# A change to a kernel

A Trainium2 kernel in Tile. Each change is traced through the code before it is run; then its result is given, and at the end why.

## The inputs

From the reference program:

~~~python
D_MODEL = 1024
BATCH = 1
SEQ = 512
DEPTH = 2
DEC_BATCH = 1
DEC_SEQ = 64
PAST_LEN = 512
CHUNK = 64
Q_BLOCK = 128
N_AB_LAYERS = (DEPTH + 1) // 2
N_SB_LAYERS = DEPTH // 2
N_SUB = 3
DN_HEADS = 8
DN_DK = 64
DN_DV = 64
DN_WIDTH = DN_HEADS * DN_DK
DN_CONV = 4
SC_WIDTH = D_MODEL // 2
SC_CONV = 3
AB_PROJ = 3 * DN_WIDTH + DN_HEADS * DN_DV + 2 * DN_HEADS + 3 * SC_WIDTH
AB_OUT = DN_HEADS * DN_DV + SC_WIDTH
SB_HEADS = 16
SB_DH = D_MODEL // SB_HEADS
SB_WIDTH = SB_HEADS * SB_DH
D_FF = 2816
NORM_EPS = 1e-6
kernel_name = 'hybrid_gdn_shortconv_stickbreak_stream_step'
~~~

The reference program's inputs, by name, type and shape:

~~~text
x_prompt: float32 [1, 512, 1024]
x_sample: float32 [1, 64, 1024]
c_prompt: float32 [1, 1024]
c_sample: float32 [1, 1024]
state_delta: float32 [1, 1, 8, 64, 64]
state_qkv_conv: float32 [1, 1, 3, 1536]
state_sconv: float32 [1, 1, 2, 512]
cache_k: float32 [1, 1, 16, 512, 64]
cache_v: float32 [1, 1, 16, 512, 64]
norm_g: float32 [2, 3, 1024]
ada_w: float32 [2, 1024, 9216]
ada_b: float32 [2, 9216]
ff_w_in: float32 [2, 2, 1024, 5632]
ff_w_out: float32 [2, 2, 2816, 1024]
ab_w_in: float32 [1, 1024, 3600]
ab_conv_qkv: float32 [1, 4, 1536]
dn_A_log: float32 [1, 8]
dn_dt_bias: float32 [1, 8]
dn_norm_g: float32 [1, 64]
sc_conv: float32 [1, 3, 512]
ab_w_out: float32 [1, 1024, 1024]
sb_w_qkv: float32 [1, 1024, 3072]
sb_w_out: float32 [1, 1024, 1024]
final_g: float32 [1024]
~~~

## The kernel

This version passes the check below. Parts that the changes do not touch are left out, as marked.

~~~python
from contextlib import ExitStack
import concourse.bass as bass
import concourse.tile as tile
from concourse import mybir
from concourse._compat import with_exitstack
import concourse._compat as _compat
def _warn_once_fixed(msg, *args, **kwargs):
    kwargs.pop("level", None)
    pass
_compat.warn_once_per_call_stack = _warn_once_fixed
_compat.log.warn_once_per_call_stack = _warn_once_fixed
try:
# ... lines 13 to 21 left out
OP = mybir.AluOpType
AX = mybir.AxisListType
P = 128
NT = 576
NPR = 512
HALF = ((0, 288), (288, 576))
# ... lines 28 to 33 left out
RAW = 582
# ... lines 35 to 38 left out
LOV = ((),())
# ... lines 40 to 89 left out
    return sum(len(t[2]) for t in gr)
# ... lines 91 to 168 left out
        ps = any(str(x.space) == bass.MemoryType.PSUM for x in ins + [out])
# ... lines 170 to 190 left out
    def __init__(self, model, pool, bufs=1):
        self.m, self.pool, self.bufs = model, pool, bufs
    def tile(self, shape, dt, name, bufs=None):
        kw = {"bufs": bufs} if bufs else {}
        t = self.pool.tile(shape, dt, name=name, **kw)
        self.m.alloc((id(self), name), bufs or self.bufs, t.tensor.name)
        return t
    def free(self, name, bufs=None):
# ... lines 199 to 203 left out
        _, kt, r = at
        half = r.start // 288
        return self.t[:, half, kt % 2, kt // 2, r.start - 288 * half:r.stop - 288 * half]
class Sched:
# ... lines 208 to 214 left out
    def spawn(self, gen, at=0.0, low=False):
# ... lines 216 to 235 left out
    def finish(self, t):
        self.until(lambda: t[2])
    def until(self, done):
        while not done():
            u = min(self.tasks, key=lambda v: v[0])
            self.m.t["PE"] = max(self.clock, u[0], self.room())
            self._step(u)
@with_exitstack
def encoder_step(ctx: ExitStack, tc: tile.TileContext, a, o):
    nc = tc.nc
    M = Model()
    pairs = plan()
    grans, offs, off = [], {}, 0
    for i, pr in enumerate(pairs):
# ... lines 250 to 254 left out
    wst = Ring(M, ctx.enter_context(tc.tile_pool(name="wst", bufs=3)), 3)
    wsp = Ring(M, ctx.enter_context(tc.tile_pool(name="wsp", bufs=4)), 4)
    psum = Ring(M, ctx.enter_context(tc.tile_pool(name="psum", bufs=4, space=bass.MemoryType.PSUM)), 4)
    S = Sched(M, lambda: psum.free("a"))
    dram = Ring(M, ctx.enter_context(tc.tile_pool(name="dram", bufs=2, space=bass.MemoryType.DRAM)), 2)
    ctx.enter_context(tc.manual_schedule())
    V, A, G, T = (Eng(M, n, e) for n, e in (("DVE", nc.vector), ("ACT", nc.scalar), ("POOL", nc.gpsimd),
# ... lines 262 to 264 left out
        outs, ins = ([x] if hasattr(x.tensor, "bufs") else [] for x in (out, in_))
# ... lines 266 to 270 left out
    x = base.tile([P, 8, NT], F32, name="x")
# ... lines 272 to 281 left out
    ident, Ule, Lgt, Ulb, Lgb, vis = (cm[:, i, :] for i in range(6))
    sm = {}
    c0 = 0
    for n, sh in SMALL:
# ... lines 286 to 288 left out
        v = small[:, c0:c0 + k]
        if len(sh) == 2:
            v = v.rearrange("p (a b) -> p a b", b=sh[1])
        if len(sh) == 3:
            v = v.rearrange("p (a b c) -> p a b c", b=sh[1], c=sh[2])
        sm[n] = v
# ... lines 295 to 300 stand in the diff
        if nxt[0] < len(grans):
            i, g = grans[nxt[0]]
            nxt[0] += 1
            n = blocks(pairs[i][g]) * P
            t = wst.tile([P, 1024], F32, name="stage")
            st[i, g] = t
            dma(t[:, :n], bass.AP(tensor=a["w"].tensor, offset=a["w"].offset + offs[i, g],
                                                ap=[[n, P], [1, n]]))
    def seven(i):
        return i < len(pairs) and pairs[i][0][0][2] == EVEN_ODD
    S2M = [False]
    ss = {}
    spool = [None]
    HB = 4 * P
    def w_split(i, src, E=V, by_dma=False):
        n = Model.size(src)
        if n == HB:
            h, l = (wsp.tile([P, HB], F32R, name=m, bufs=1) for m in ("wh3", "wl3"))
# ... lines 319 to 331 stand in the diff
        if n in (1, 3):
            ss[i, n] = spool[0].tile([P, 1152], F32, name="ss", bufs=2)[:, :1024]
        x1, x2 = ss[i, 1], ss.get((i, 3))
        if n == 1:
            V.tensor_sub(x1[:, HB:], a21, a22)
        if n == 2:
            V.tensor_sub(x1[:, :HB], x1[:, HB:], a11)
        if n == 3:
            V.tensor_sub(x2[:, :HB], a11, a21)
        if n == 4:
# ... lines 342 to 376 stand in the diff
            w_dma()
    pos = [0]
    def dense(evacs, ks=None, inter=False, mid=None):
        evacs = evacs if isinstance(evacs, (list, tuple)) else [evacs]
        i0, n = pos[0], len(evacs)
        pos[0] += n
        wts = [None] * n
        for half, (t0, t1) in enumerate(HALF):
            if half == 1 and mid:
                mid()
            for q in range(n):
                i = i0 + q
                tiles = [t for gr in pairs[i] for t in gr]
                if half == 0:
                    wts[q] = wt.pop(i)
                if n == 1:
                    w_prep(i + 1, half)
                elif half == q and not inter:
# ... lines 395 to 399 left out
                def mm(g, k):
                    b = g * len(pairs[i]) // len(tiles)
                    wh, wl = wts[q][b]
                    c = (nk * (g - b * len(pairs[i][0])) + k) * P
                    kt = (ks or tiles[g][2])[k]
                    f, l = k == 0, k == nk - 1
                    H, L = (XH, XL) if ks is None else SRC
# ... lines 407 to 410 left out
                    T.matmul(ps[g], wh[:, c:c + P], H[:, kt, t0:t1], start=f, stop=False)
                    T.matmul(ps[g], wh[:, c:c + P], L[:, kt, t0:t1], start=False, stop=False)
                    T.matmul(ps[g], wl[:, c:c + P], H[:, kt, t0:t1], start=False, stop=l)
# ... lines 414 to 425 left out
    TH, TL = {}, {}
    def dense7(evac):
        i = pos[0]
        pos[0] += 1
        nxt7 = seven(i + 1)
        h0, h1 = slice(0, 288), slice(288, 576)
# ... lines 432 to 435 left out
        order = (("P1", 0, x11), ("P2", 0, x21), ("P6", 1, t(2)), ("P5", 1, t(1)), ("P7", 2, t(3)), ("P3", 2, x22),
                 ("P4", 3, t(4)))
        bank = {}
        for n, (name, u, xf) in enumerate(order):
            b = {"P2": "b", "P5": "c", "P3": "c"}.get(name, "a")
# ... lines 441 to 443 left out
            c0 = HB if name in ("P2", "P5", "P3") else 0
            for k in range(4):
                c = c0 + k * P
                H, L = xf(k)
                f, e = k == 0 and name in ("P1", "P2", "P5"), k == 3
                kw = {"skip_group_check": True}
                T.matmul(bank[b], wh[:, c:c + P], H, start=f, stop=False, **kw)
                T.matmul(bank[b], wh[:, c:c + P], L, start=False, stop=False, **kw)
                T.matmul(bank[b], wl[:, c:c + P], H, start=False, stop=e, **kw)
                S.tick()
            evac(name, bank[b])
# ... lines 455 to 472 stand in the diff
        nc.gpsimd.dma_start(out, in_, accum_op=OP.add)
        M.issue("POOL", [out], [in_], 1000.0)
        M.t["ACC"] = max(M.t["ACC"], M.t["POOL"] + 1300.0) + 4.0 * P * Model.size(out) / 130.0
        M.mark([out], [in_], M.t["ACC"] + 700.0, "POOL")
    def t_task(pool, ready):
# ... lines 478 to 481 left out
        def parts(n, t):
            A.activation(TH[0][:, n], t, AF.Copy)
            V.tensor_sub(TL[0][:, n], t, TH[0][:, n].bitcast(F32))
        t1, t4 = (TL[0][:, n].bitcast(F32) for n in (0, 3))
        for n, t, par in ((0, t1, 0), (3, t4, 1)):
            A.activation(TL[0][:, n], H(par, 0), AF.Copy)
            acc_dma(t, L(par, 0))
        while not ready():
            yield S.clock + 500.0
        t3, t2 = (pool.tile([P, 1152], F32, name="ss", bufs=2).rearrange("p (k t) -> p k t", t=288) for _ in range(2))
        V.tensor_add(t3, H(0, 1), L(0, 1))
        V.tensor_add(t2, H(1, 1), L(1, 1))
        yield M.ready(t1, t2, t3)
        acc_dma(t1, t3)
        acc_dma(t3, t2)
        acc_dma(t2, t1)
        acc_dma(t4, t2)
# ... lines 499 to 502 left out
        parts(0, t1)
        yield M.ready(t4) + 2000.0
        parts(3, t4)
    def dense_first(evacs, feed):
        pos[0] = 2
        ps = {}
        def mm(q, kt):
            for half, (t0, t1) in enumerate(HALF):
                for g in range(2):
# ... lines 512 to 515 left out
                    T.matmul(ps[q, g, half], wh[:, c:c + P], XH[:, kt, t0:t1], start=kt == 0, stop=False)
                    T.matmul(ps[q, g, half], wh[:, c:c + P], XL[:, kt, t0:t1], start=False, stop=False)
                    T.matmul(ps[q, g, half], wl[:, c:c + P], XH[:, kt, t0:t1], start=False, stop=kt == 7)
        for step in FIRST.split():
            if step[0] == "f":
                feed(int(step[1]))
            elif step == "s":
                feed.scales[0](1)
            elif step == "t":
                feed.scales[1]()
                feed.scales[2](1)
            else:
                q, kt = int(step[0]), int(step[1])
                mm(q, kt)
                if kt == 7:
                    wt.pop(q)
# ... lines 532 to 538 left out
    def rsqrt(v, y, t):
        V.tensor_scalar(y.bitcast(I32), v.bitcast(I32), -0.5, float(0x5F1FFFF9), op0=OP.mult, op1=OP.add)
        d = 3.17e-7
        for c1, c2 in ((0.703952253 * 2.38924456, -0.703952253), (1.5 * (1 + d), -0.5 * (1 + d))):
# ... lines 543 to 546 left out
    def stats(pool, m, half, E=G):
        t0, t1 = HALF[half]
# ... lines 549 to 560 left out
        ps = psum.tile([P, 6], F32, name="a")[:96, :n]
# ... lines 562 to 574 left out
    def norm(pool, half, out):
# ... lines 576 to 580 left out
        late = []
        for kt in range(8):
# ... lines 583 to 588 left out
    def modulated(pool, l, s, dsh=DSH):
        def out(kt, half, r):
            t0 = HALF[half][0]
# ... lines 592 to 603 left out
            E = V if kt in LOV[half] else G
# ... lines 605 to 608 left out
        for t0, t1 in HALF:
# ... lines 610 to 612 left out
    def residual(l, s, m, half, ps):
        S.until(lambda: (l, s * 3 + 2) in made)
        t0 = HALF[half][0]
        for c0, c1, g in GROUPS[half]:
# ... lines 617 to 619 left out
    def ada_dma(pool, todo, bufs):
        if todo:
            l, n = todo.pop(0)
            aw[l, n] = pool.tile([P, D], F32, name="aw", bufs=bufs)
            dma(aw[l, n], a["ada"][l, n])
    def ada_tile(pool, cb, l, j, kt):
        w = aw.pop((l, j * 8 + kt))
# ... lines 627 to 630 left out
    made = set()
    def ada_end(l, j, k0=0, n=8):
        if k0 + n == 8:
            made.add((l, j))
        m = mod[:, l, j, k0:k0 + n]
        b = sm["ada_b"][:, l, j * 8 + k0:j * 8 + k0 + n].unsqueeze(2).to_broadcast([P, n, 2])
        V.tensor_add(m, m, b)
        s, kind = divmod(j, 3)
        if kind == 1:
            gn = sm["norm_g"][:, l * 3 + s, k0:k0 + n].unsqueeze(2).to_broadcast([P, n, 2])
            V.scalar_tensor_tensor(m, m, 1.0, gn, op0=OP.add, op1=OP.mult)
# ... lines 642 to 644 left out
    def ada_task(pool, todo, every, bufs=2):
# ... lines 646 to 659 left out
    def last_pairs(pool, l, s, ks, out):
        task = {}
        def mk(ms):
            def evac(g, half, ps):
                residual(l, s, ms[g], half, ps)
                stats(pool, ms[g], half)
                if ms[g] == 7:
                    task[half] = S.spawn(norm_task(half))
            return evac
# ... lines 669 to 677 left out
    def start_sub(task, evacs, after=None):
# ... lines 679 to 682 left out
        if after:
            after()
        dense(evacs, inter=True, mid=mid)
    def ffn(l, s, pool, task, out):
        spool[0] = pool
        tt = []
        late = {}
        def evac7(jj):
            g, up = {}, {}
# ... lines 692 to 726 stand in the diff
                if step == "P3":
                    V.tensor_sub(up[1], up[0], up[1])
                    V.tensor_sub(g[1], ps, g[1])
                if step == "P4":
                    A.activation(g[1], g[1], AF.Silu)
                    products(ps)
            return evac
        for ci, (j0, nj) in enumerate(CHUNKS):
            HH = pool.tile([P, 8, NT], F32R, name="HH")
            HL = pool.tile([P, 8, NT], F32R, name="HL")
            for jj in range(nj):
                gate = {}
                def evac(g, half, ps, jj=jj, gate=gate):
                    t0, t1 = HALF[half]
                    if g == 0:
# ... lines 742 to 748 stand in the diff
                if ci == 0 and jj == 0:
                    ev0 = evac
                elif ci == 0 and jj == 1:
                    if callable(task):
                        dense_first([ev0, evac], task)
                        tt.append(S.spawn(t_task(pool, lambda: True)))
                    else:
                        start_sub(task, [ev0, evac], lambda: tt.append(S.spawn(t_task(pool, lambda: task[1][2]))))
                elif seven(pos[0]):
                    dense7(evac7(jj))
                else:
                    if seven(pos[0] + 1):
                        S.finish(tt.pop())
                    dense(evac)
# ... lines 763 to 769 left out
    def mixer0(pool, task, npool):
        sy = pool.tile([P, 8, NT], F32, name="sy")
# ... lines 772 to 775 left out
        A.activation(LgtR, Lgt, AF.Copy)
        A.activation(LgbR, Lgb, AF.Copy)
# ... lines 778 to 784 left out
        def ab_task(ab):
            yield M.ready(ab[:64, 0:NT])
            pt = psum.tile([P, 5, 64], F32, name="a")
            for u in range(5):
                c = u * P
                if u < 4:
                    T.transpose(pt[:, u, :], ab[:64, c:c + P], ident[:64, :64])
                else:
                    for h in range(2):
                        T.matmul(pt[h * 64:h * 64 + 64, u, :], ab[:64, c:c + 64], ident[:64, :64], start=True, stop=True)
# ... lines 795 to 801 left out
            A.activation(e, na, AF.Exp, scale=-1.0)
            xa = pool.tile([P, 8], F32, name="xa")
            A.activation(xa, sm["A_log"], AF.Exp)
            V.tensor_scalar(s1, e, 2.0, None, op0=OP.add)
# ... lines 806 to 809 left out
            for k in (13, 11, 9, 7, 5, 3):
                V.scalar_tensor_tensor(q, q, 1.0 / k, p2, op0=OP.add, op1=OP.mult)
            V.scalar_tensor_tensor(q, q, 1.0, s1, op0=OP.add, op1=OP.mult)
            V.tensor_scalar(sa, sa, 0.0, None, op0=OP.max)
            V.scalar_tensor_tensor(q, q, 2.0, sa, op0=OP.mult, op1=OP.add)
            V.scalar_tensor_tensor(g, q, -1.0, xa[:, None, :].to_broadcast([P, 5, 8]), op0=OP.mult, op1=OP.mult)
            A.activation(gh, g, AF.Copy)
            V.tensor_sub(gl, g, gh.bitcast(F32))
            for i, src in enumerate((gh, gl)):
                for h in range(2):
                    r = slice(h * 64, h * 64 + 64)
                    G.tensor_copy(gs[r, i], src[r, 4, h::2].bitcast(F32))
            yield M.ready(g)
            pg = psum.tile([P, 3, 5, 8], F32, name="a")
            for i, (m, mb) in enumerate(((Ule, Ulb), (Lgt, Lgb), (ones, None))):
                T.matmul(pg[:, i, 0:4, :], m, g[:, 0:4, :], start=True, stop=True)
                if mb is not None:
# ... lines 827 to 830 left out
            for i, src in enumerate((beta, EG[:, 0], EG[:, 1])):
                for h in range(2):
                    G.tensor_copy(B9[:, i, :, h:8:2].rearrange("p a n -> p n a"),
                                  src[:, 0:4, h::2])
                    r = slice(h * 64, h * 64 + 64)
                    G.tensor_copy(B9[r, i, :, 8], src[r, 4, h::2])
            S.spawn(decay_task(0))
        def raw_evac(i, raw, half, ps):
            if half == 0:
                G.memset(raw[:, 0:3], 0.0)
                G.tensor_copy(raw[:, 515:518], sm["sconv_qkv"][:, i])
                A.activation(raw[:, 3:291], ps, AF.Copy)
            else:
                A.activation(raw[:, 291:515], ps[:, 0:224], AF.Copy)
                A.activation(raw[:, 518:582], ps[:, 224:288], AF.Copy)
        def conv_task(c, i, raw, out):
            w = sm["w_qkv"][:, {"q": 0, "k": 4, "v": 8}[c] + i]
            for j in range(4):
                while M.t["DVE"] > S.clock + SLACK:
                    yield M.t["DVE"] - SLACK
                if j == 0:
                    V.tensor_scalar(out, raw[:, 0:CV], w[:, 0:1], None, op0=OP.mult)
# ... lines 853 to 863 stand in the diff
            for j in range(1, taps):
                V.scalar_tensor_tensor(out, raw[:, j:j + n], w[:, j:j + 1], out, op0=OP.mult, op1=OP.add)
        KQ, VT, decay = {}, {}, {}
        lock = set()
        def take(k):
            while k in lock:
                yield S.clock + 300.0
            lock.add(k)
# ... lines 872 to 878 left out
        def decay_task(p):
# ... lines 880 to 884 left out
            for h, r in enumerate((slice(0, 64), slice(64, 128))):
# ... lines 886 to 892 left out
            G.memset(PS, 0.0)
            for r in (slice(0, 64), slice(64, 128)):
                A.activation(PS[r, r], pd[r], AF.Exp)
                G.affine_select(PS[r, r], PS[r, r], pattern=[[1, 64]], base=0, channel_multiplier=-1,
                                compare_op=OP.is_ge, fill=0.0)
            for h in range(2):
# ... lines 899 to 902 left out
                for r, src in ((rh, gh), (rl, gl)):
                    V.tensor_mul(r, Ule[:, None, :].to_broadcast([P, 4, P]),
                                 src[:, 0:4, c:c + 1].bitcast(F32).to_broadcast([P, 4, P]))
# ... lines 906 to 911 left out
                G.affine_select(DM[h], DM[h], pattern=[[0, 4], [1, P]], base=0, channel_multiplier=-1,
# ... lines 913 to 915 left out
        def t2k(parts, n, dt=F32):
            return pool.tile([P, NT], dt, name="t2k", bufs=3)[:parts, :n]
        def gdn_pair(p, kq, vt):
            h0, h1 = slice(0, 64), slice(64, 128)
            hs = (h0, h1)
            yield from take("prep")
            while not prev["abt"][2] or len(convs) < 3 * p + 3 or not all(t[2] for t in convs[3 * p:3 * p + 3]):
                yield S.clock + 300.0
            yield M.ready(kq, vt)
# ... lines 925 to 930 left out
            for n in range(4):
                T.transpose(pk[:, n, :], kq[:, 0, n * P:(n + 1) * P], ident)
            A.activation(ktok, pk, AF.Copy)
            V.tensor_mul(sq, ktok, ktok)
            V.tensor_reduce(ssq[:, 0:8], sq.rearrange("p n (h d) -> p n h d", h=2), axis=AX.X, op=OP.add)
            yield S.clock + 300.0
            pq = psum.tile([P, 4, P], F32, name="a")
            for n in range(4):
                T.transpose(pq[:, n, :], kq[:, 1, n * P:(n + 1) * P], ident)
            sq = t2k(P, 4 * P).rearrange("p (n t) -> p n t", t=P)
            A.activation(sq, pq, AF.Square)
            V.tensor_reduce(ssq[:, 9:17], sq.rearrange("p n (h d) -> p n h d", h=2), axis=AX.X, op=OP.add)
            pt = psum.tile([P, 3, 64], F32, name="a")
            for h, r in enumerate(hs):
                for i, src in enumerate((kq[r, 0, SOFF:CV], kq[r, 1, SOFF:CV], vt[r, SOFF:CV])):
                    T.matmul(pt[r, i, :], src, ident[r, r], start=True, stop=True)
# ... lines 947 to 949 left out
            V.tensor_reduce(ssq[:, 8:18:9], sq2, axis=AX.X, op=OP.add)
            rs = pool.tile([P, 18], F32, name="rs", bufs=3)
            tt = pool.tile([P, 18], F32, name="tt")
            V.tensor_scalar(ssq, ssq, EPS, None, op0=OP.add)
# ... lines 954 to 962 left out
            V.tensor_scalar(sc[:, 3], rq, 0.125, None, op0=OP.mult)
            V.tensor_mul(sc[:, 4], sc[:, 3], eg)
            V.tensor_scalar(sc[:, 5], eg, -1.0, None, op0=OP.mult)
            c1, c3, c4, c5, c6, neg = (sc[:, i] for i in range(6))
            yield S.clock + 300.0
# ... lines 968 to 973 stand in the diff
            k3 = ktok.rearrange("p n (h d) -> p (n h) d", h=2)
            G.tensor_mul(k3, k3, c4[:, 0:8].unsqueeze(2).to_broadcast([P, 8, 64]))
            G.tensor_scalar(stok[:, 0], stok[:, 0], c4[:, 8:9], None, op0=OP.mult)
            nat = own(p, "nat", [P, 9, P], 1158)
            while p not in decay:
                yield S.clock + 500.0
            DM, PS = decay[p]
            for h in range(2):
                yield M.ready(DM[h])
                for n0 in (0, 2):
# ... lines 984 to 988 left out
                    for i in range(2):
                        n = n0 + i
                        ci = 2 * n + h
                        V.scalar_tensor_tensor(nat[:, h * 4 + n], pk[:, i, 0], c1[:, ci:ci + 1], DM[h][:, n],
# ... lines 993 to 996 left out
            G.memset(nat[:, 8], 0.0)
# ... lines 998 to 1001 left out
            for h, r in enumerate(hs):
                V.scalar_tensor_tensor(nat[r, 8, r], pk[r, 0], c1[r, 8:9], PS[r, r], op0=OP.mult, op1=OP.mult)
# ... lines 1004 to 1008 left out
        r4 = [slice(32 * i, 32 * i + 32) for i in range(4)]
# ... lines 1010 to 1013 left out
        def spill(src, dst):
            d = dram.tile([9, P, 32], F32, name="dz")
            rows, blk = d.rearrange("u p t -> p u t"), d.rearrange("u (b s) t -> (u b) s t", s=32)
            dma(rows if src.shape[0] == P else blk, src)
            dma(dst, rows if dst.shape[0] == P else blk)
        def inverse(nat):
# ... lines 1020 to 1022 left out
            G.memset(tb, 0.0)
            G.memset(bass.AP(tensor=tb.tensor, offset=tb.offset, ap=[tb.ap[0], [33, 32]]), 1.0)
            cd = t2k(P, 288).rearrange("p (u t) -> p u t", t=32)
            for b, r in enumerate(r4):
                (V.tensor_copy(cd[r], nat[r, :, r]) if b % 2 else A.activation(cd[r], nat[r, :, r], AF.Copy))
# ... lines 1028 to 1039 left out
            A.activation(z, tb.rearrange("p t s -> p s t"), AF.Copy)
# ... lines 1041 to 1049 left out
            V.tensor_scalar(vv[:, :, 0:16], po, sm["low"], None, op0=OP.mult)
# ... lines 1051 to 1093 left out
        def gdn_chunks(p, ktok, stok, nv, sc, nat, DM, PS):
            c1, c3, c4, c5, c6, neg = (sc[:, i] for i in range(6))
# ... lines 1096 to 1183 left out
            V.tensor_reduce(vr, so, axis=AX.X, op=OP.add)
            V.tensor_scalar(vr, vr, 1.0 / 64.0, EPS, op0=OP.mult, op1=OP.add)
# ... lines 1186 to 1193 left out
            for n in range(4):
                T.transpose(pt[:, n, :], ot[:, 2 * n:2 * n + 2], ident)
# ... lines 1196 to 1198 left out
            for r in hs:
                T.matmul(pt[r], ot[r, 8], ident[r, r], start=True, stop=True)
            lock.remove("chunk")
            V.scalar_tensor_tensor(sy[:, p, NPR:NT], pt, sm["dn_g"], sy[:, p, NPR:NT], op0=OP.mult, op1=OP.mult)
        zdone = set()
        raws, conv_in = {}, {}
        def evac_for(names):
            def evac(g, half, ps):
                nm = names[g]
                t0, t1 = HALF[half]
                c, i = nm[0], nm[1:]
                if nm == "ab":
                    if half == 0:
                        prev["ab"] = sy[:, 3]
                    A.activation(prev["ab"][:64, t0:t1], ps[:64], AF.Copy)
# ... lines 1214 to 1217 left out
                if c in "kqv":
                    if half == 0:
                        if c == "k":
                            if i == 3:
                                S.until(lambda: len(gdn_tasks) > 0 and gdn_tasks[0][2])
# ... lines 1223 to 1230 left out
                    if half == 1:
                        raw = raws.pop(nm)
                        out = {"k": lambda: KQ[i][:, 0], "q": lambda: KQ[i][:, 1], "v": lambda: VT[i]}[c]()
                        G.tensor_copy(cst[:, ti, 0], raw[:, 512:515])
                        G.tensor_copy(cst[:, ti, 1], raw[:, 579:582])
                        convs.append(S.spawn(conv_task(c, i, raw, out), low=True))
                        if c == "v":
                            gdn_tasks.append(S.spawn(gdn_pair(i, KQ[i], VT[i])))
                elif c == "z":
                    A.activation(sy[:, i, t0:t1], ps, AF.Silu)
                    if half == 1:
                        zdone.add(i)
                elif c == "B":
                    if half == 0:
                        bt = raw_tile()[:, :NT]
                        conv_in["B", i] = bt
# ... lines 1247 to 1252 stand in the diff
                    A.activation(conv_in["C", i][:, half], ps, AF.Copy)
                elif c == "x":
                    if half == 0:
                        conv_in["x"] = raw_tile()
                        G.memset(conv_in["x"][:, 0:2], 0.0)
                        G.tensor_copy(conv_in["x"][:, 514:516], sm["sconv_sc"][:, i])
                        V.tensor_mul(conv_in["x"][:, 2:290], ps, conv_in["C", i][:, 0])
                    else:
                        cx = conv_in["x"]
                        V.tensor_mul(cx[:, 290:514], ps[:, 0:224], conv_in["C", i][:, 1, 0:224])
                        V.tensor_mul(cx[:, 516:580], ps[:, 224:288], conv_in["C", i][:, 1, 224:288])
                        G.tensor_copy(sst[:, i, 0], cx[:, 512:514])
# ... lines 1265 to 1270 stand in the diff
                continue
            if n == 1:
                start_sub(task, [evac_for(MIX0[0]), evac_for(names)])
                share[0] = True
                xd = dram.tile([P, 8, NT], F32, name="xd")
                dma(xd, x)
            else:
                dense(evac_for(names))
        S.until(lambda: len(gdn_tasks) > 2 and gdn_tasks[2][2])
# ... lines 1280 to 1284 left out
        S.until(lambda: len(gdn_tasks) > 3 and all(t[2] for t in gdn_tasks))
        split(sy, ABO[1])
        dma(o["qkvconv"], cst)
        dma(o["sconv"], sst)
        share[0] = False
        return last_pairs(npool, 0, 1, ABO[1], modulated(npool, 0, 2))
    def mixer1(pool, task, npool, at):
# ... lines 1292 to 1298 stand in the diff
            for h in range(2):
# ... lines 1300 to 1306 stand in the diff
        def att_pair(p, qf, kf, vf):
            while p and not att_tasks[p - 1][2]:
                yield S.clock + 300.0
            yield M.ready(qf, kf, vf)
            ck = pool.tile([P, NPR], F32, name="ck")
            dma(ck, a["ck"][p])
# ... lines 1313 to 1316 left out
            kH = pool.tile([P, NT], F32R, name="kH")
            kL = pool.tile([P, NT], F32R, name="kL")
            cH = pool.tile([P, NPR], F32R, name="cH")
            cL = pool.tile([P, NPR], F32R, name="cL")
            A.activation(kH, kf, AF.Copy)
            V.tensor_sub(kL, kf, kH.bitcast(F32))
            for r in hs:
                dH = qbH[r, :, r]
                A.activation(dH, qf[r].rearrange("p (b t) -> p b t", t=64), AF.Copy)
                V.tensor_sub(qbL[r, :, r], qf[r].rearrange("p (b t) -> p b t", t=64), dH.bitcast(F32))
            vt = pool.tile([P, 5, P], F32, name="vtk")
            pt = psum.tile([P, 4, P], F32, name="a")
            for n in range(4):
                T.transpose(pt[:, n, :], vf[:, n * P:(n + 1) * P], ident)
            A.activation(vt[:, 0:4], pt, AF.Copy)
            pt = psum.tile([P, P], F32, name="a")
            T.transpose(pt[:64], vf[:, NPR:NT], ident)
            V.tensor_copy(vt[:64, 4], pt[:64])
            A.activation(cH, ck, AF.Copy)
# ... lines 1336 to 1338 left out
            def scores(i):
                N = 64 * (i + 1) if i < 8 else NT
                sg = pool.tile([P, NT], F32, name="sg", bufs=2)
                sn = pool.tile([P, NT], F32, name="sn", bufs=2)
                parts = [(0, N, kH, kL, 0)] if i < 8 else [(0, NPR, cH, cL, 0), (NPR, NT, kH, kL, NPR)]
                for c0, c1, H, L, k0 in parts:
# ... lines 1345 to 1356 stand in the diff
                V.tensor_tensor_scan(rev(cp), rev(sn), ones[:, 0:1].to_broadcast([P, N]), 1.0, op0=OP.mult, op1=OP.mult)
                V.tensor_mul(sg[:, 0:N], sg[:, 0:N], cp[:, 1:N + 1])
                sgs[i] = sg
            def transp(i):
                sg = sgs.pop(i)
                N = 64 * (i + 1) if i < 8 else NT
# ... lines 1363 to 1368 left out
                nj = N // P
                pt = psum.tile([P, 4, P], F32, name="a")
                for j in range(nj):
                    T.transpose(pt[:, j, :], sg[:, j * P:(j + 1) * P], ident)
                if N % P:
                    pl = psum.tile([P, P], F32, name="a")
                    T.transpose(pl[:64], sg[:, nj * P:N], ident)
                if i < 8:
                    w = wts[i // 4]
                    qc = slice((i % 4) * 64, (i % 4) * 64 + 64)
                    if nj:
                        A.activation(w[:, 0:nj, :, qc], pt[:, 0:nj].rearrange("p j (h q) -> p j h q", h=2), AF.Copy)
                    if N % P:
                        G.memset(w[64:, nj, :, qc], 0.0)
                        V.tensor_copy(w[:64, nj, :, qc], pl[:64].rearrange("p (h q) -> p h q", h=2))
                else:
                    w = wts[2]
                    A.activation(w[:, 0:4], pt, AF.Copy)
                    V.tensor_copy(w[:64, 4], pl[:64])
            def pv(gi):
                po = psum.tile([P, 256], F32, name="a")
                w = wts.pop(gi)
                if gi < 2:
                    nj = 2 * gi + 2
                    for j in range(nj):
                        q0 = 128 if j == nj - 1 else 0
                        for h, r in enumerate(hs):
                            T.matmul(po[r, q0:], vt[:, j, r], w[:, j, h, q0:], start=j == 0, stop=j == nj - 1)
                    A.activation(so[:, p, gi * 256:gi * 256 + 256], po, AF.Copy)
                else:
                    for j in range(5):
                        for h, r in enumerate(hs):
                            if j < 4:
                                T.matmul(po[r, 0:64], vc[:, j, r], w[:, j, r], start=j == 0, stop=False)
                            else:
                                T.matmul(po[r, 0:64], vt[:64, 4, r], w[:64, 4, r], start=False, stop=True)
                    A.activation(so[:, p, NPR:NT], po[:, 0:64], AF.Copy)
# ... lines 1406 to 1417 left out
        def evac_for(names):
            def evac(g, half, ps):
                nm = names[g]
                t0, t1 = HALF[half]
                c, i = nm[0], int(nm[1:])
                if half == 0:
                    if i > 2:
                        S.finish(att_tasks[i - 3])
                    qkv[nm] = pool.tile([P, NT], F32, name=c + "f", bufs=3)
                A.activation(qkv[nm][:, t0:t1], ps, AF.Copy)
                if c == "v" and half == 1:
                    att_tasks.append(S.spawn(att_pair(i, qkv.pop(f"q{i}"), qkv.pop(f"k{i}"), qkv.pop(f"v{i}"))))
# ... lines 1430 to 1449 left out
    def final(kt, half, r):
        t0, t1 = HALF[half]
# ... lines 1452 to 1461 left out
    with tc.tile_pool(name="ada", bufs=1) as ap, tc.tile_pool(name="ffn", bufs=1) as fp:
# ... lines 1463 to 1478 left out
        def shift(kt):
            ada_tile(ap, cb, 0, 0, kt)
            m = mod[:, 0, 0, kt]
            V.tensor_scalar(m, m, sm["ada_b"][:, 0, kt:kt + 1], None, op0=OP.add)
# ... lines 1483 to 1486 left out
        w_dma()
        w_dma()
        ada_load(1)
        ada_load(2)
        w_dma()
# ... lines 1492 to 1494 left out
        G.memset(row, 0.0)
# ... lines 1496 to 1507 left out
        sel = bass.AP(tensor=ident.tensor, offset=ident.offset, ap=[ident.ap[0], [32, 4], [1, 2]])
# ... lines 1509 to 1515 left out
        def scales_out():
            pr, pc = bank[0][:, 0:128], bank[0][:, 128:136]
            for i in range(4):
                q = slice(32 * i, 32 * i + 2)
                A.activation(row[q], pr[q], AF.Copy)
# ... lines 1521 to 1526 left out
        w_prep(0, 0, G)
        scales_out()
        w_prep(0, 1, G)
# ... lines 1530 to 1533 left out
        for half in range(2):
            pb = spread(rr[:, 3 * half:3 * half + 3])
            r[half] = npool.tile([P, 288], F32, name=f"acc{half}")
            A.activation(r[half], pb, AF.Copy)
        w_dma()
        scales_end(0)
        out0 = modulated(npool, 0, 0, ((), ()))
        def feed(kt):
            for half in range(2):
                out0(kt, half, r[half])()
            if kt in (1, 2):
# ... lines 1545 to 1550 stand in the diff
                    w_dma()
                dma(cm[:, 1:], a["cm"][:, 1:])
        feed.scales = scales, scales_out, scales_end
        task = feed
        at = S.spawn(ada_task(ap, [(0, j) for j in range(2, 8)], 6200.0))
        S2M[0] = True
# ... lines 1557 to 1563 left out
        at = S.spawn(ada_task(ap, [(0, 8)] + [(1, j) for j in range(5)], 9500.0))
# ... lines 1565 to 1567 left out
    S2M[0] = False
    with tc.tile_pool(name="m1", bufs=1) as mp:
        mp = Ring(M, mp)
        at = S.spawn(ada_task(mp, [(1, j) for j in (5, 6, 7)], 8500.0, 1))
        task = mixer1(mp, task, npool, at)
    with tc.tile_pool(name="ffn", bufs=1) as fp:
        fp = Ring(M, fp)
        yo["pool"] = fp
        at = S.spawn(ada_task(fp, [(1, 8)], 8000.0))
# ... lines 1577 to 1579 left out
SMALL = [("ada_b", (2, 72)), ("norm_g", (6, 8)), ("final_g", (8,)), ("w_qkv", (12, 4)), ("w_sc", (4, 3)),
         ("dn_g", (1,)), ("dt_bias", (8,)), ("A_log", (8,)), ("sconv_qkv", (12, 3)), ("sconv_sc", (4, 2)), ("cT", (8, 2)), ("low", (1,))]
def kernel(**inputs):
# ... lines 1583 to 1589 left out
    src = {}
    for f in range(4):
        src["in", f] = a["ff_w_in"][f // 2, f % 2]
        src["out", f] = a["ff_w_out"][f // 2, f % 2]
    src["ab", 0] = a["ab_w_in"][0]
    src["abo", 0] = a["ab_w_out"][0]
    src["sb", 0] = a["sb_w_qkv"][0]
    src["sbo", 0] = a["sb_w_out"][0]
# ... lines 1598 to 1601 left out
    for pr in plan():
        for gr in pr:
            tiles = []
            for s, f, ks, c in gr:
                w = wab if c == "ab" else src[s, f][:, c:c + P]
# ... lines 1607 to 1611 left out
    xT = xall.T.reshape(8, P, NT).transpose(1, 0, 2)
# ... lines 1613 to 1631 left out
    same = (r // 64) == (c // 64)
# ... lines 1633 to 1665 left out
~~~

## The check

Each version is built for the chip and then run in the instruction-level simulator with its race detector on. The run must end, and the outputs must be finite and agree with the reference within bounds. A version can fail by a data race, a semaphore race, a deadlock, NaN or inf, wrong values, a read of memory that it has not written, or a refusal by the build. The simulator fills memory that was never written with NaN and refuses most reads of bytes that still belong to an earlier tile. Tile gives a tile its slot at its first write; tiles of one tag take their slots in the order in which the code first writes them, while other ready work may be reordered; a deadlock over slots is found when the kernel is built. The race detector takes semaphore waits and drains, with what follows from them, as order. Queue order serves between TensorE's matmuls and transposes, except in the row-tile case below; on another engine it does not order a compute instruction's write after an earlier compute instruction's read, whatever the distance. It also counts as data races, when nothing orders them, two engines on one PSUM bank and 32-partition quadrant, reads included; two matmuls from different row tiles of one tiling mode into one bank and quadrant; and two Pool instructions in which different Q7 cores both read or both write the same 16 partitions, the cores being counted from each operand's start partition. A wait on an engine's compute instruction covers its earlier compute instructions. Most reads of SBUF or PSUM bytes last written under another tensor's name are refused, padding included.

## Change 1, to the kernel above

~~~diff
--- before.py
+++ after.py
@@ -295,6 +295,7 @@
         c0 += k
     st, wt = {}, {}
     nxt = [0]
+    first_sb = [p for p in pairs if p[0][0][0] == "sb"][0]
     share = [False]
     paused = [False]
     def w_dma():
@@ -319,13 +320,14 @@
         else:
             h, l = wsp.tile([P, 1024], F32R, name="wh"), wsp.tile([P, 1024], F32R, name="wl")
         wt.setdefault(i, []).append((h, l))
-        for c in range(0, n, HB):
-            A.activation(h[:, c:c + HB], src[:, c:c + HB], AF.Copy)
-        if by_dma:
-            A.activation(l[:, :n], src, AF.Copy, scale=-1.0)
-            acc_dma(l[:, :n].bitcast(F32), src)
-            return
-        E.tensor_sub(l[:, :n], src, h[:, :n].bitcast(F32))
+        A.activation(h[:, :n], src, AF.Copy)
+        def rest():
+            if by_dma:
+                A.activation(l[:, :n], src, AF.Copy, scale=-1.0)
+                acc_dma(l[:, :n].bitcast(F32), src)
+            else:
+                E.tensor_sub(l[:, :n], src, h[:, :n].bitcast(F32))
+        return rest
     def w_sum(i, n):
         g0, g1 = st[i, 0], st[i, 1]
         a11, a12, a21, a22 = g0[:, :HB], g0[:, HB:], g1[:, :HB], g1[:, HB:]
@@ -342,35 +344,46 @@
             V.tensor_add(x2[:, HB:], a12, x1[:, :HB])
     def w_tile(i, n):
         if n == 0:
-            w_split(i, st[i, 0], by_dma=S2M[0])
+            rest = w_split(i, st[i, 0], by_dma=S2M[0])
         if n == 1:
-            w_split(i, ss[i, 1])
+            rest = w_split(i, ss[i, 1])
         if n == 2:
-            w_split(i, ss.pop((i, 3)))
-            ss.pop((i, 1))
-            st.pop((i, 0))
-            w_dma()
+            rest = w_split(i, ss[i, 3])
         if n == 3:
-            w_split(i, st[i, 1][:, HB:], by_dma=S2M[0])
-            st.pop((i, 1))
-            w_dma()
+            rest = w_split(i, st[i, 1][:, HB:])
+        def after():
+            rest()
+            if n == 2:
+                ss.pop((i, 3))
+                ss.pop((i, 1))
+                st.pop((i, 0))
+                w_dma()
+            if n == 3:
+                st.pop((i, 1))
+                w_dma()
+        return after
     def w_prep(i, g, E=None):
         if i >= len(pairs) or g >= len(pairs[i]):
             return
         if seven(i):
             if g == 0:
                 w_sum(i, 1)
-                w_tile(i, 0)
+                w_tile(i, 0)()
                 w_sum(i, 2)
             else:
                 w_sum(i, 3)
-                w_tile(i, 1)
+                w_tile(i, 1)()
             return
         h, l = wsp.tile([P, 1024], F32R, name="wh"), wsp.tile([P, 1024], F32R, name="wl")
         wt.setdefault(i, []).append((h, l))
         s = st.pop((i, g))
         n = blocks(pairs[i][g]) * P
         A.activation(h[:, :n], s[:, :n], AF.Copy)
+        if g == 0 and pairs[i][g][0][0] == "sb" and pairs[i] != first_sb and pairs[i - 1] != first_sb:
+            A.activation(l[:, :n], s[:, :n], AF.Copy, scale=-1.0)
+            acc_dma(l[:, :n].bitcast(F32), s[:, :n])
+            w_dma()
+            return
         E = E or G if E or share[0] and M.t["POOL"] + 1.1 * n < M.t["DVE"] else V
         E.tensor_sub(l[:, :n], s[:, :n], h[:, :n].bitcast(F32))
         if not paused[0]:
@@ -455,18 +468,32 @@
             if n == 0:
                 if len(wt[i]) < 3:
                     w_sum(i, 4)
-                    w_tile(i, 2)
-                w_tile(i, 3)
-            if nxt7:
-                for k in {1: (1,), 2: (2,), 4: (3, 4)}.get(n, ()):
-                    w_sum(i + 1, k)
-                k = {0: 0, 3: 1, 5: 2}.get(n)
-                if k is not None:
-                    w_tile(i + 1, k)
-            elif n in (2, 4):
+                    w_tile(i, 2)()
+                if nxt7:
+                    rest = w_tile(i + 1, 0)
+            if n == 1 and nxt7:
+                rest()
+            if n < 3:
+                evac(n, None)
+            if nxt7 and n in (1, 2):
+                w_sum(i + 1, n)
+            if n == 2:
+                rest = w_tile(i, 3)
+            if n == 3:
+                rest()
+                if nxt7:
+                    w_sum(i + 1, 3)
+            if nxt7 and n == 4:
+                w_sum(i + 1, 4)
+                w_tile(i + 1, 1)()
+            if nxt7 and n == 5:
+                rest = w_tile(i + 1, 2)
+            if nxt7 and n == 6:
+                rest()
+            if not nxt7 and n in (2, 4):
                 w_prep(i + 1, n // 2 - 1)
         if not nxt7:
-            for n in (0, 1, 2):
+            for n in range(3):
                 evac(n, None)
         wt.pop(i)
     def acc_dma(out, in_):
@@ -692,35 +719,29 @@
             t0s = HALF[0][0], HALF[1][0]
             HHc, HLc = HH, HL
             def products(ps):
-                hm = {}
+                hm = pool.tile([P, NT], F32, name="hm")
                 def mul():
                     for half in (1, 0):
-                        hm[half] = pool.tile([P, 288], F32, name="hm", bufs=2)
-                        V.tensor_mul(hm[half], g[half], up[1] if half else ps)
-                def high():
-                    for half in (1, 0):
-                        A.activation(HHc[:, jj, t0s[half]:t0s[half] + 288], hm[half], AF.Copy)
-                def low():
-                    for half in (1, 0):
-                        r = slice(t0s[half], t0s[half] + 288)
-                        V.tensor_sub(HLc[:, jj, r], hm[half], HHc[:, jj, r].bitcast(F32))
-                late.update({0: mul, 1: high, 2: low})
+                        t0, t1 = HALF[half]
+                        V.tensor_mul(hm[:, t0:t1], g[half], up[1] if half else ps)
+                late.update({0: mul, 1: lambda: A.activation(HHc[:, jj], hm, AF.Copy),
+                             2: lambda: V.tensor_sub(HLc[:, jj], hm, HHc[:, jj].bitcast(F32))})
             def copy(name, ps, bufs):
                 t = pool.tile([P, 288], F32, name=name, bufs=bufs)
                 A.activation(t, ps, AF.Copy)
                 return t
             def evac(step, ps):
+                if step in late:
+                    late.pop(step)()
                 if step == "P1":
                     g[0] = copy("sg", ps, 3)
-                n = {"P1": 0, "P2": 1, "P6": 2}.get(step, step)
+                if step == "P2":
+                    V.tensor_add(g[0], g[0], ps)
                 if step == "P6":
                     g[1] = copy("sg", ps, 3)
-                if n in late:
-                    late.pop(n)()
-                if step == "P2":
-                    V.tensor_add(g[0], g[0], ps)
                 if step == "P5":
-                    up[0] = copy("hm", ps, 2)
+                    up[0] = pool.tile([P, NT], F32, name="hm")[:, :288]
+                    A.activation(up[0], ps, AF.Copy)
                     A.activation(g[0], g[0], AF.Silu)
                 if step == "P7":
                     up[1] = copy("up", ps, 1)
@@ -742,7 +763,7 @@
                         gate[half] = pool.tile([P, 288], F32, name="sg", bufs=3)
                         A.activation(gate[half], ps, AF.Silu)
                     else:
-                        h = pool.tile([P, 288], F32, name="hm", bufs=2)
+                        h = pool.tile([P, 288], F32, name="up") if half else pool.tile([P, NT], F32, name="hm")[:, :288]
                         V.tensor_mul(h, gate[half], ps)
                         A.activation(HH[:, jj, t0:t1], h, AF.Copy)
                         V.tensor_sub(HL[:, jj, t0:t1], h, HH[:, jj, t0:t1].bitcast(F32))
@@ -853,11 +874,17 @@
                 else:
                     V.scalar_tensor_tensor(out, raw[:, j:j + CV], w[:, j:j + 1], out, op0=OP.mult, op1=OP.add)
                 yield S.clock
+            give(raw)
             yield M.ready(out)
             A.activation(out, out, AF.Silu)
         def raw_tile():
-            S.until(lambda: sum(not t[2] for t in convs) < 3)
-            return pool.tile([P, RAW], F32, name="raw", bufs=4)
+            S.until(lambda: sum(not t[2] for t in convs) < 3 and len(holds) < 4)
+            t = pool.tile([P, RAW], F32, name="raw", bufs=4)
+            holds.add(t.tensor.name)
+            return t
+        holds = set()
+        def give(t):
+            holds.discard(t.tensor.name)
         convs = []
         def conv(raw, out, w, taps, n):
             V.tensor_scalar(out, raw[:, 0:n], w[:, 0:1], None, op0=OP.mult)
@@ -968,6 +995,7 @@
             pv = psum.tile([P, 4, P], F32, name="a")
             for n in range(4):
                 T.transpose(pv[:, n, :], vt[:, n * P:(n + 1) * P], ident)
+            give(vt)
             V.tensor_mul(nv.rearrange("p n (h d) -> p (n h) d", h=2), pv.rearrange("p n (h d) -> p (n h) d", h=2),
                          nrm[:, 0:8].unsqueeze(2).to_broadcast([P, 8, 64]))
             V.tensor_scalar(stok[:, 2], stok[:, 2], nrm[:, 8:9], None, op0=OP.mult)
@@ -1247,6 +1275,7 @@
                     A.activation(conv_in["B", i][:, t0:t1], ps, AF.Copy)
                     if half == 1:
                         V.tensor_mul(sy[:, 4 + i], sy[:, 4 + i], conv_in["B", i])
+                        give(conv_in["B", i])
                 elif c == "C":
                     if half == 0:
                         conv_in["C", i] = raw_tile()[:, :NT].rearrange("p (h t) -> p h t", h=2)
@@ -1265,6 +1294,8 @@
                         G.tensor_copy(sst[:, i, 1], cx[:, 578:580])
                         conv(cx, sy[:, 4 + i, 0:512], sm["w_sc"][:, i], 3, 512)
                         conv(cx[:, 514:580], sy[:, 4 + i, 512:576], sm["w_sc"][:, i], 3, 64)
+                        give(cx)
+                        give(conv_in["C", i])
             return evac
         for n, names in enumerate(MIX0):
             if n == 0:
@@ -1292,7 +1323,9 @@
         so = pool.tile([P, 8, NT], F32, name="so")
         qbH = pool.tile([P, 9, P], F32R, name="qbH")
         qbL = pool.tile([P, 9, P], F32R, name="qbL")
-        inv = pool.tile([P, 64], F32, name="inv")
+        identR = pool.tile([P, P], F32R, name="idR")
+        hide = pool.tile([P, 64], F32R, name="hide")
+        A.activation(identR, ident, AF.Copy)
         zf = pool.tile([P, 64], F32, name="zf")
         V.memset(zf, 0.0)
         for qb in (qbH, qbL):
@@ -1300,7 +1333,7 @@
                 r, c = slice(h * 64, h * 64 + 64), slice(64 - h * 64, 128 - h * 64)
                 V.tensor_copy(qb[r, :, c], zf[r, None, :].to_broadcast([64, 9, 64]))
         visb = vis[:, 0:64]
-        V.tensor_scalar(inv, visb, -1.0, 1.0, op0=OP.mult, op1=OP.add)
+        V.tensor_scalar(hide, visb, 1e30, -1e30, op0=OP.mult, op1=OP.add)
         att_tasks = []
         qkv = {}
         hs = (slice(0, 64), slice(64, 128))
@@ -1345,12 +1378,11 @@
                     n = c1 - c0
                     ps = psum.tile([P, 512], F32, name="a")
                     for j, (q, k) in enumerate(((qbH, H), (qbH, L), (qbL, H))):
-                        T.matmul(ps[:, :n], q[:, i], k[:, k0:k0 + n], start=j == 0, stop=j == 2)
+                        T.matmul(ps[:, :n], q[:, i], k[:, k0:k0 + n], start=j == 0, stop=j == 2, skip_group_check=True)
+                        if j == 0 and c1 == N:
+                            T.matmul(ps[:, n - 64:n], identR, hide, start=False, stop=False, skip_group_check=True)
                     A.activation(sg[:, c0:c1], ps[:, :n], AF.Sigmoid, scale=0.125)
                     A.activation(sn[:, c0:c1], ps[:, :n], AF.Sigmoid, scale=-0.125)
-                G.tensor_mul(sg[:, N - 64:N], sg[:, N - 64:N], visb)
-                G.tensor_mul(sn[:, N - 64:N], sn[:, N - 64:N], visb)
-                G.tensor_add(sn[:, N - 64:N], sn[:, N - 64:N], inv)
                 cp = pool.tile([P, NT + 1], F32, name="cp")
                 V.memset(cp[:, N:N + 1], 1.0)
                 rev = lambda t: bass.AP(tensor=t.tensor, offset=t.offset + N - 1, ap=[t.ap[0], [-1, N]])
@@ -1545,6 +1577,8 @@
                 w_prep(1, kt - 1, G)
             if kt < 7:
                 shift(kt + 1)
+            if kt == 6:
+                w_dma()
             if kt == 4:
                 paused[0] = False
                 for _ in range(2):
~~~

### Trace

1. Hunks in order.
- `first_sb`: a new name, the first pair whose kind is "sb".
- `w_split`: one ACT copy into `h`; the low part is deferred into `rest`.
- `w_tile`: returns `after`; tile 3 loses `by_dma`; pops and `w_dma` move into `after`.
- `w_prep`: immediate calls; a new accumulate-DMA path for later "sb" pairs at g == 0.
- `dense7`: new placement of tiles, sums and `evac(n, None)`; touches tags wh, wl, wh3, wl3, ss, stage.
- `products`/`evac`: `hm` becomes one [P, 576] tile, bufs 1; dense `evac` uses "hm" and "up".
- `mixer0`: `holds`/`give` around tag "raw".
- `mixer1`: `identR` and `hide` replace `inv`; an extra matmul replaces three Pool ops.
- `feed`: one more `w_dma()` at kt 6.

2. Is the low part right on each path? `A.activation(l, src, AF.Copy, scale=-1.0)` into F32R gives -h. `acc_dma` then adds src, giving src - h, equal to `tensor_sub`. The "sb" path uses the same arithmetic over `[:, :n]`. The accumulate reads and rewrites `l`, with ACT as the earlier writer and TensorE as the later reader. Both are tile accesses that Tile orders by semaphore. The issue is from GpSimd, where the Trainium skill's DMA page puts accumulation. `pairs[i - 1]` has i > 0, since pair 0 is a feed-forward pair.

3. Does `rest` ever name the wrong closure in `dense7`? With nxt7: n=0 sets it to tile (i+1,0) and n=1 calls it; n=2 sets tile (i,3) and n=3 calls it; n=5 sets (i+1,2) and n=6 calls it. Without nxt7 only n=2/n=3 use it. No overwrite happens before a call. Tile (i,3) is used by P4 at n=6 with its low part written at n=3. Tile (i+1,2) is first used at n=4 of the next call. The lists append in order 0,1,2,3 for each pair.

4. Are the sums ready and intact? Tile (i+1,1) reads `ss[i+1,1]` at n=4. Its halves are written at n=1 and n=2, and w_sum 3 and 4 write only x2. x2 is written at n=3 (left half) and n=4 (right half), then read at n=5/6. "ss" has two buffers: the current pair's are last read at n=6 of the previous call, or at n=0 by the immediate `w_tile(i, 2)()`, while the next pair's first write is at n=1. The tag does not lock.

5. wh/wl slots, four each. At n=0: (i,0),(i,1),(i,2) plus (i+1,0), four. At n=4 (i+1,1) needs (i,0), last used by P2 at n=1. At n=5 (i+1,2) needs (i,1), last used by P5 at n=3. wh3/wl3 have one buffer: the previous P4 precedes the write at n=2. All these waits point backwards.

6. Are the stage granules present? `w_tile(i+1, 0)` at n=0 needs st[i+1,0], and the old tile 3 that freed (i,1) at n=0 is now at n=3. So three granules must be live where two were enough. Printed loads at the start: three, then one before `scales_end`, four in all, with the four pops of pairs 0 and 1 by kt=2. The two at kt=4 give (2,0),(2,1), and the new one at kt=6 gives (3,0): three live. This assumes `paused` is set in unprinted lines, which the count of three slots supports. First seven call: (i,0),(i,1),(i+1,0) live; n=0 frees (i,0) and loads (i+1,1); n=1 reads it. n=3 frees (i,1), loads (i+2,0). n=6 frees (i+1,0), loads (i+2,1). The next call starts with (i+1,1),(i+2,0),(i+2,1), so its n=0 read finds its key. Last call, not nxt7: pops at n=2, 3 and 4, each followed by one load. The count stays three and never exceeds the slots; the kt=6 line is exactly what keeps the key present.

7. Deferred products. P4 sets late {0,1,2}. Next call: P1 copies into the third "sg" slot, then `evac(0, None)` runs mul. It reads the old g and up and the old P4 bank, which is still held. n=1 writes HH, n=2 writes HL. P6's copy precedes only HL's write and needs an sg slot freed by mul at n=0. hm with one buffer: up[0] ends at P3's subtraction, hm is written at the next n=0 and read at n=1/n=2, and the new up[0] starts at P5, n=3. "up" is freed at n=0 and rewritten at P7. mul covers columns 288–575 and 0–287, so the 576-wide copy reads nothing unwritten. Without nxt7 `for n in range(3)` flushes. `HHc` and `jj` are captured per call. Dense `evac` in half 0 writes and reads the same 288 columns of hm. The bytes per partition are unchanged: 2304 against 2×1152.

8. Can `len(holds) < 4` wait for ever? Conv inputs are given after the last tap, x and C at x's second half, B after its product, and VT after the pv transposes. Views keep `.tensor.name`. The vt readers (the `pt` matmuls, then `pv`) precede `give(vt)`. The tasks that free the conv raws and VT are run by `S.until`. The allocation lines for VT and the MIX0 order are left out. The wait is scheduling code only, and four slots were already the physical limit. `give(vt)` on a tile of another tag would only discard an absent name.

9. The mask. `hide` = vis*1e30 - 1e30: exactly 0 where visible, -1e30 where hidden. identR^T @ hide puts row p of hide on partition p, the same row that the old visb product used. All other products are 0 times a finite number. For i=0: n=64, columns 0:64. For i=4: n=320, columns 256:320. For i=8: the first part has c1=512 ≠ 576 and is skipped; the second has n=64, columns 0:64. These are the old N-64:N.

10. Accumulation bits. j=0 starts over all n columns, clears the bank's bits and sets them for n. The mask matmul has start=False on a subset, so it adds, and j=1,2 add too. The PSUM page of the Trainium skill gives that rule. Operands are all F32R in SBUF over 128 rows, one row tile, one bank. Sigmoid(-1.25e29) is 0 and Sigmoid(+1.25e29) is 1, matching sg*vis and sn*vis+inv. No infinity enters an operand. The scan and the product then read ACT's output directly, and the removed Pool ops carried no other dependency.

11. Space: `identR` adds 512 bytes in m1, hide equals inv. The total cannot be formed from the printed lines, and the growth is small.

12. Weighing. No certain fault was met. Residual risks are the unprinted `paused` state, raw allocations in unprinted lines, and 512 bytes in m1. The riskiest new access is st[i+1,0] at n=0 of `dense7`, closed by `if kt == 6: w_dma()`. The forecast is that this version will pass.

Verdict before the run: it passes the check (chance of passing: 82 in 100).

### Result

The version passed the check.

## Why change 1 passed

A near version deadlocked:

~~~text
DeadlockException: Deadlock detected!
Tile stage_10124 (needed by I-10125, InstDMACopy from kernel.py::264) is waiting for a slot of tag 'stage' (without tag= or offset=, a tile's tag is its name) of pool 'wst' (bufs=3); all of that tag's slots are held by stage_9737, stage_9864, stage_9894.
Tile hm_10015 (needed by I-10016, InstTensorTensor from kernel.py::156) is waiting for a slot of tag 'hm' (without tag= or offset=, a tile's tag is its name) of pool 'ffn' (bufs=1); all of that tag's slots are held by hm_9934.
If the tiles on a line above must be live at the same time, raise bufs= for their tag or give some of them another tag.
  line 1686, in kernel: with tile.TileContext(nc) as tc:
~~~

From that version to this one:

~~~diff
--- before.py
+++ after.py
@@ -764,7 +764,5 @@
                         A.activation(gate[half], ps, AF.Silu)
                     else:
-                        if half == 0:
-                            gate["h"] = pool.tile([P, NT], F32, name="hm")
-                        h = gate["h"][:, t0:t1]
+                        h = pool.tile([P, 288], F32, name="up") if half else pool.tile([P, NT], F32, name="hm")[:, :288]
                         V.tensor_mul(h, gate[half], ps)
                         A.activation(HH[:, jj, t0:t1], h, AF.Copy)
~~~

The place most easily broken is the ordinary feed-forward `evac`, now that tag "hm" has one slot. `dense` runs `for half, (t0, t1) in enumerate(HALF):` outside `for q in range(n):`. When `start_sub` hands `[ev0, evac]` to `dense`, the order is therefore jj 0 half 0, jj 1 half 0, jj 0 half 1, jj 1 half 1. The evacuation lines of `dense_first`, the other caller of the pair, are left out.

The near version allocated `gate["h"]` in half 0 and wrote it again in half 1. The jj 0 tile was still needed when jj 1 asked for its own. The message says so: `hm_10015`, needed by an InstTensorTensor (`V.tensor_mul(h, gate[half], ps)`), waits for the one slot held by `hm_9934`. That these are the jj 1 and jj 0 tiles is likely, since the message names no jj. The `stage_10124` line is likely a consequence.

The rule comes from the message and the check: a tag with `bufs=1` cannot hold two tiles that are both still needed.

This version writes `h = pool.tile([P, 288], F32, name="up") if half else pool.tile([P, NT], F32, name="hm")[:, :288]`. Each tile is finished by the `V.tensor_sub(HL...)` of the same call. No "hm" or "up" tile stays live into the next evacuation, so one slot is enough in either order. The near version's deadlock was found in the build, so nothing of it reached a chip.

The trace in hindsight. The forecast was right. Step 7 came nearest. It noted that dense `evac` "in half 0 writes and reads the same 288 columns of hm", but it never ran the two-evacuator order in which a tile kept across halves deadlocks.

Step 12 is false where it says "st[i+1,0] at n=0 of `dense7`, closed by `if kt == 6: w_dma()`". With only two granules live, the first seven call pops (i,0) in `w_tile(i, 2)()`, and its `w_dma()` enters (i+1,0) before `w_tile(i + 1, 0)` reads it. The key missing first would be st[i+1,1], read by `w_sum(i + 1, 1)` at n=1. Step 6 makes the same slip in "exactly what keeps the key present".

Step 6 assumed the `paused` state and step 8 guessed at left-out allocations. The pass settles both for the build and simulator.

To carry over. When a tag is cut to one slot, run the evacuations in the order of the loops that call them, several evacuators per half included, and check that no tile of that tag is still needed when the next one is first written.
